# Elementwise work moved from GPSIMD to VectorE across the weight and FFN stages, with lane rates and pauses retuned

A Trainium2 kernel in Tile, reviewed for correctness before it was run.

## The reference

~~~python
import math
import jax, jax.numpy as jnp
from jax import lax
import numpy as np
D_MODEL = 1024
BATCH = 1
SEQ = 2048
DEPTH = 1
D_MIX = D_MODEL
HEAD_DIM = 64
N_Q_HEADS = 8
N_KV_HEADS = 2
Q_PER_KV = N_Q_HEADS // N_KV_HEADS
D_ATTN = N_Q_HEADS * HEAD_DIM
D_CONV = D_MIX - D_ATTN
CONV_WIDTH = 31
WINDOW = 128
BLOCK = 128
N_BUCKETS = 32
MAX_EXACT = N_BUCKETS // 2
MAX_DISTANCE = 128
D_FF = int(math.ceil(8 * D_MODEL / 3 / 256) * 256)
EPS = 1e-6
D_Q = N_Q_HEADS * HEAD_DIM
D_KV = N_KV_HEADS * HEAD_DIM
D_IN = D_Q + 2 * D_KV + 2 * D_CONV
kernel_name = "hymba_conformer_swa_sink_hybrid"
def rms_norm(x, g):
    xf = x.astype(jnp.float32)
    y = xf * lax.rsqrt(jnp.mean(xf * xf, axis=-1, keepdims=True) + EPS)
    return (y * g.astype(jnp.float32)).astype(x.dtype)
def layer_norm(x, g, b):
    xf = x.astype(jnp.float32)
    mu = jnp.mean(xf, axis=-1, keepdims=True)
    var = jnp.mean(jnp.square(xf - mu), axis=-1, keepdims=True)
    y = (xf - mu) * lax.rsqrt(var + EPS)
    return (y * g.astype(jnp.float32) + b.astype(jnp.float32)).astype(x.dtype)
def t5_causal_bucket(dist):
    is_small = dist < MAX_EXACT
    d = jnp.maximum(dist, 1).astype(jnp.float32)
    large = MAX_EXACT + (jnp.log(d / MAX_EXACT) / math.log(MAX_DISTANCE / MAX_EXACT)
                         * (N_BUCKETS - MAX_EXACT)).astype(jnp.int32)
    large = jnp.minimum(large, N_BUCKETS - 1)
    return jnp.where(is_small, dist, large)
def conformer_conv(u, conv_dw, conv_dw_b, conv_ln_g, conv_ln_b, w_conv_pw):
    a, gate = jnp.split(u, 2, axis=-1)
    h = a * jax.nn.sigmoid(gate)
    h = lax.conv_general_dilated(
        h, conv_dw[:, None, :].astype(h.dtype), window_strides=(1,),
        padding=[(CONV_WIDTH - 1, 0)],
        dimension_numbers=("NWC", "WIO", "NWC"),
        feature_group_count=D_CONV) + conv_dw_b
    h = jax.nn.silu(layer_norm(h, conv_ln_g, conv_ln_b))
    return h @ w_conv_pw
def sliding_window_attention(q, k, v, attn_sinks, rel_bias):
    B, S = q.shape[0], q.shape[1]
    nb = S // BLOCK
    qb = q.reshape(B, nb, BLOCK, N_KV_HEADS, Q_PER_KV, HEAD_DIM)
    pad = ((0, 0), (BLOCK, 0), (0, 0), (0, 0))
    kp, vp = jnp.pad(k, pad), jnp.pad(v, pad)
    def band(t):
        prev = t[:, :S].reshape(B, nb, BLOCK, N_KV_HEADS, HEAD_DIM)
        cur = t[:, BLOCK:].reshape(B, nb, BLOCK, N_KV_HEADS, HEAD_DIM)
        return jnp.concatenate([prev, cur], axis=2)
    kb, vb = band(kp), band(vp)
    scale = 1.0 / math.sqrt(HEAD_DIM)
    s = jnp.einsum("bnqhgd,bnkhd->bnhgqk", qb, kb).astype(jnp.float32) * scale
    qi = jnp.arange(BLOCK)[:, None]
    kj = jnp.arange(2 * BLOCK)[None, :]
    dist = qi + BLOCK - kj
    in_band = (dist >= 0) & (dist < WINDOW)
    bucket = t5_causal_bucket(jnp.maximum(dist, 0))
    bias = rel_bias.astype(jnp.float32)[bucket]
    bias = jnp.transpose(bias, (2, 0, 1)).reshape(N_KV_HEADS, Q_PER_KV, BLOCK, 2 * BLOCK)
    blk = jnp.arange(nb)[:, None, None]
    valid = in_band[None] & ((blk > 0) | (kj[None] >= BLOCK))
    s = jnp.where(valid[None, :, None, None], s + bias, -jnp.inf)
    sink = attn_sinks.astype(jnp.float32).reshape(N_KV_HEADS, Q_PER_KV, 1, 1)
    m = jnp.maximum(jnp.max(s, axis=-1, keepdims=True), sink)
    p = jnp.exp(s - m)
    denom = jnp.sum(p, axis=-1, keepdims=True) + jnp.exp(sink - m)
    p = (p / denom).astype(v.dtype)
    o = jnp.einsum("bnhgqk,bnkhd->bnqhgd", p, vb)
    return o.reshape(B, S, N_Q_HEADS * HEAD_DIM)
def setup_inputs(seed: int = 0) -> dict:
    key = jax.random.key(seed)
    ks = jax.random.split(key, 20)
    f = jnp.float32
    nrm = lambda k, shp, sc: jax.random.normal(k, shp, f) * sc
    gain = lambda k, n: 1.0 + 0.05 * jax.random.normal(k, (n,), f)
    return {
        "x": jax.random.normal(ks[0], (BATCH, SEQ, D_MODEL), f),
        "mix_pre_g": gain(ks[1], D_MODEL),
        "mix_post_g": gain(ks[2], D_MODEL),
        "ffn_pre_g": gain(ks[3], D_MODEL),
        "ffn_post_g": gain(ks[4], D_MODEL),
        "w_in": nrm(ks[5], (D_MODEL, D_IN), D_MODEL ** -0.5),
        "conv_dw": nrm(ks[6], (CONV_WIDTH, D_CONV), CONV_WIDTH ** -0.5),
        "conv_dw_b": nrm(ks[7], (D_CONV,), 0.02),
        "conv_ln_g": gain(ks[8], D_CONV),
        "conv_ln_b": nrm(ks[9], (D_CONV,), 0.02),
        "w_conv_pw": nrm(ks[10], (D_CONV, D_CONV), D_CONV ** -0.5),
        "attn_sinks": nrm(ks[11], (N_Q_HEADS,), 0.5),
        "rel_bias": nrm(ks[12], (N_BUCKETS, N_Q_HEADS), 0.5),
        "w_out": nrm(ks[13], (D_MIX, D_MODEL), D_MIX ** -0.5),
        "w_gate": nrm(ks[14], (D_MODEL, D_FF), D_MODEL ** -0.5),
        "w_up": nrm(ks[15], (D_MODEL, D_FF), D_MODEL ** -0.5),
        "w_down": nrm(ks[16], (D_FF, D_MODEL), D_FF ** -0.5),
    }
def reference(x, mix_pre_g, mix_post_g, ffn_pre_g, ffn_post_g, w_in, conv_dw, conv_dw_b,
              conv_ln_g, conv_ln_b, w_conv_pw, attn_sinks, rel_bias, w_out,
              w_gate, w_up, w_down):
    B, S, _ = x.shape
    h = x
    for _layer in range(DEPTH):
        hn = rms_norm(h, mix_pre_g)
        proj = hn @ w_in
        q = proj[..., :D_Q].reshape(B, S, N_Q_HEADS, HEAD_DIM)
        k = proj[..., D_Q:D_Q + D_KV].reshape(B, S, N_KV_HEADS, HEAD_DIM)
        v = proj[..., D_Q + D_KV:D_Q + 2 * D_KV].reshape(B, S, N_KV_HEADS, HEAD_DIM)
        u = proj[..., D_Q + 2 * D_KV:]
        attn_out = sliding_window_attention(q, k, v, attn_sinks, rel_bias)
        conv_out = conformer_conv(u, conv_dw, conv_dw_b, conv_ln_g, conv_ln_b, w_conv_pw)
        mixed = jnp.concatenate([attn_out, conv_out], axis=-1) @ w_out
        h = h + rms_norm(mixed, mix_post_g)
        hn = rms_norm(h, ffn_pre_g)
        ff = (jax.nn.silu(hn @ w_gate) * (hn @ w_up)) @ w_down
        h = h + rms_norm(ff, ffn_post_g)
    return h
_drawn_inputs = setup_inputs
def setup_inputs(seed=0):
    import zlib
    import numpy as np
    out = dict(_drawn_inputs(seed))
    spreads = {}
    factors = {'conv_ln_b': 3.676, 'attn_sinks': 8.0}
    for name, (base, spread) in spreads.items():
        noise = np.random.default_rng([zlib.crc32(name.encode()), seed]).standard_normal(out[name].shape)
        drawn = base * np.exp(spread * noise) if base else spread * noise
        out[name] = __import__('jax').numpy.asarray(drawn.astype(out[name].dtype))
    for name, factor in factors.items():
        out[name] = (out[name] * factor).astype(out[name].dtype)
    return out
~~~

## The kernel before

This version passed the check below.

Parts that the change does not touch are left out, as marked.

~~~python
import math
from contextlib import ExitStack, contextmanager
import numpy as np
import concourse.bacc as bacc
import concourse.bass as bass
import concourse.tile as tile
from concourse import bass_utils, mybir
from concourse._compat import with_exitstack
from concourse.masks import make_identity
F32 = mybir.dt.float32
F32R = mybir.dt.float32r
BF16 = mybir.dt.bfloat16
I8 = mybir.dt.int8
I32 = mybir.dt.int32
AF = mybir.ActivationFunctionType
ALU = mybir.AluOpType
PSUM = bass.MemoryType.PSUM
DRAM = bass.MemoryType.DRAM
S = 2048
D = 1024
DFF = 2816
P = 128
T = 512
NT = S // T
KC = D // P
NF = DFF // P
TAPS = 31
HALO = TAPS - 1
EPS = 1e-6
AHEAD_OF_ALL = 1 << 20
NEG = -1e30
@with_exitstack
def layer_kernel(ctx, tc, x, xT, cols, rows, sinks, relb, onehot, w_in, w_pw, w_out, w_gate, w_up, w_down, out):
    nc = tc.nc
    ctx.enter_context(nc.allow_non_contiguous_dma(reason="broadcast and skewed constant loads"))
    cst = ctx.enter_context(tc.tile_pool(name="cst", bufs=1))
    sb = ctx.enter_context(tc.tile_pool(name="sb", bufs=1))
    ps = ctx.enter_context(tc.tile_pool(name="ps", bufs=1, space=PSUM))
    dr = ctx.enter_context(tc.tile_pool(name="dr", bufs=1, space=DRAM))
# ... lines 40 to 44 left out
    BUFS = dict(x=4, p=4, wx=1, gb=2, hl=8, ql=4, chl=5, mid=4, mb=2, fa=4, at=2, fc=5, glu=2, yt=1, raw=2, w=6, vd=2, wz=2)
    def t_(tag, shape, dt=F32):
        return sb.tile(list(shape), dt, tag=tag, name=nm(tag), bufs=BUFS[tag])
# ... lines 48 to 53 left out
    def sm(n, dt=F32):
        kind = "A" if lab[0][0] == "G" else lab[0][0]
        return sb.tile([P, 8], dt, tag="sm" + kind, name=nm("sm"), bufs={"C": 8, "W": 4}.get(kind, 16))[:, 0:n]
    def bank(tag, bufs):
        return ps.tile([P, T], F32, tag=tag, name=nm(tag), bufs=bufs)
# ... lines 59 to 61 left out
    act = nc.scalar.activation
    paced = [False]
    pace = {"main": None, "tied": None}
    def dve(op):
        def emit(*args, **kw):
# ... lines 67 to 69 left out
            elif pace["main"] is not None and pace["main"] is not pace["tied"]:
                tc.add_manual_dep(
# ... lines 72 to 81 left out
    vts = dve(nc.vector.tensor_scalar)
    ptt = nc.gpsimd.tensor_tensor
    inlane = [False]
    lead_pe = [None]
    def mat(*args, **kw):
# ... lines 87 to 99 left out
    def behind(r, others):
        for x in others:
            if x is not None:
                tc.add_manual_dep(
# ... lines 104 to 108 left out
    def tied(r):
        if lead_pe[0] is not None and lead_pe[0] is not r:
            after_first(lead_pe[0], r)
        return r
    later = []
    def defer(n, emit):
        later.append([n, emit])
    def run_later():
        for item in later:
            item[0] -= 1
        while later and later[0][0] <= 0:
            later.pop(0)[1]()
    def split_w(raw, tag, low=None, made=False, on_pool=True):
        w = tag if not isinstance(tag, str) else hl(tag)
        if made:
            nc.sync.dma_start(w[:, 1].bitcast(F32), low)
        act(w[:, 0], raw, AF.Copy)
        if not made:
            (ptt if on_pool else vtt)(w[:, 1], raw, w[:, 0].bitcast(F32), ALU.subtract)
            if low is not None:
                (nc.gpsimd if on_pool or lab[0][0] == "W" else nc.sync).dma_start(low, w[:, 1].bitcast(F32))
        return w
    def weight(src, low, made, raw=None, on_pool=True):
        if raw is None:
            raw = t_("raw", (P, 2, T))
            nc.sync.dma_start(raw, src)
        return [split_w(raw[:, n], "w", low[n], made, on_pool) for n in range(2)]
    def kweight(u, made, raw=None):
        hs = weight(w_in[u].rearrange("p (a b) -> p a b", a=2), lo_in[u], made, raw, u < TAPS0)
        return [(hs[k // 4][:, 0, (k % 4) * P : (k % 4 + 1) * P], hs[k // 4][:, 1, (k % 4) * P : (k % 4 + 1) * P]) for k in range(KC)]
    def rsqrt(ssq, n, mean_over, beside_taps=True):
        v = sm(n)
        y = sm(n)
        t = sm(n)
        vts(v, ssq, 1.0 / mean_over, EPS, ALU.mult, ALU.add)
        vts(y.bitcast(I32), v.bitcast(I32), 1, None, ALU.logical_shift_right)
        vts(y.bitcast(I32), y.bitcast(I32), -1, 0x5F3759DF, ALU.mult, ALU.add)
        for _ in range(3):
            if beside_taps:
                ptt(t, y, y, ALU.mult)
                ptt(t, t, v, ALU.mult)
                nc.gpsimd.tensor_scalar(t, t, -0.5, 1.5, ALU.mult, ALU.add)
                ptt(y, t, y, ALU.mult)
            else:
                vtt(t, y, y, ALU.mult)
                stt(t, v, -0.5, t, ALU.mult, ALU.mult)
                stt(y, t, 1.5, y, ALU.add, ALU.mult)
        return y
    def rsqrt_one(a, b):
        v, y, w, vs = (sm(1) for _ in range(4))
        stt(v, a, EPS, b, ALU.add, ALU.add)
        vts(y.bitcast(I32), v.bitcast(I32), 1, None, ALU.logical_shift_right)
        vts(y.bitcast(I32), y.bitcast(I32), -1, 0x5F3759DF, ALU.mult, ALU.add)
        vts(vs, v, -(2.0**-13), None, ALU.mult)
        for f, d in ((v, -3.0), (v, -12.0), (vs, 3 * 2.0**-5)):
            stt(w, y, f, y, ALU.mult, ALU.mult)
            stt(y, w, d, y, ALU.add, ALU.mult)
        return y
    def after_first(first, r):
        tc.add_manual_dep(
# ... lines 169 to 180 left out
    lo_in = dr.tile([2 * KC - 2, 2, P, T], F32, name="lo_in")
    lo_out = dr.tile([2, KC, P, T], F32, name="lo_out")
    ident = cst.tile([P, P], F32, name="ident")
    make_identity(nc, ident)
    NCOL = cols.shape[1]
    colt = cst.tile([P, NCOL], F32, name="colt")
    nc.sync.dma_start(colt, cols)
    w0 = t_("raw", (P, 2, T))
    x0 = []
    for i in range(4):
        xt = f4("x", (P, 2, T))
        for j in range(2):
            if i == 0:
                nc.sync.dma_start(w0[:, j], w_in[0, :, j * T : (j + 1) * T])
            nc.sync.dma_start(xt[:, j], xT[2 * i + j, :, 0:T])
        x0.append(xt)
    ones = cst.tile([P, 1], F32, name="ones")
# ... lines 198 to 206 left out
    lnh = cst.tile([P, 8], F32, name="lnh")
    vts(lnh, colt[:, 20:28], 0.5, None, ALU.mult)
    snk = cst.tile([P, 8], F32, name="snk")
    nc.sync.dma_start(snk, sinks.partition_broadcast(P))
    nsnk = cst.tile([P, 8], F32, name="nsnk")
    vts(nsnk, snk, -1.0, None, ALU.mult)
    mixT = dr.tile([KC, P, S], F32, name="mixT")
    h_scr = dr.tile([S, D], F32, name="h_scr")
    w_join = dr.tile([4, P, D], F32, name="w_join")
    neg = cst.tile([P, 1], F32, name="neg")
    nc.vector.memset(neg, NEG)
    upper = cst.tile([P, P], I8, name="upper")
# ... lines 219 to 222 left out
    kz = cst.tile([P, 2, P + T], F32R, name="kz")
    nc.gpsimd.memset(kz[:, :, 0:P].bitcast(F32), 0.0)
    junk = cst.tile([P, D], BF16, name="junk")
    vtok = cst.tile([P, 5, P], F32, name="vtok")
    glu_scr = dr.tile([4, P, S], F32, name="glu_scr")
    hn_scr = dr.tile([S, D], F32, name="hn_scr")
    y_scr = dr.tile([4, P, S], F32, name="y_scr")
# ... lines 230 to 264 left out
    def norm_x(t, xs, acc):
# ... lines 266 to 269 left out
        else:
            o = bank_of()
            for s in range(4):
                mat(o[:, s : s + 1], acc[:, s * P : (s + 1) * P], ones, start=True, stop=True)
            r = rsqrt(o[:, 0:4], 4, D, False)
        dg = f2("gb")
        for s in range(4):
# ... lines 277 to 285 left out
    def split_x(t, xs, rb, ks):
        lab[0] = f"A{t}"
        hn = []
        for k in ks:
            xk = xs[k // 2][:, k % 2]
            hk = hl(TGA[t][k])
            if rb is None:
                act(hk[:, 0], xk, AF.Copy, scale=g_pre[:, k : k + 1])
                stt(hk[:, 1], xk, g_pre[:, k : k + 1], hk[:, 0].bitcast(F32), ALU.mult, ALU.subtract)
            else:
                stt(xk, xk, g_pre[:, k : k + 1], rb, ALU.mult, ALU.mult)
                act(hk[:, 0], xk, AF.Copy)
                vtt(hk[:, 1], xk, hk[:, 0].bitcast(F32), ALU.subtract)
            hn.append(hk)
        return hn
    def stage_a(t, hn, before_kv, hooks, post=None):
        L = f"A{t}"
# ... lines 303 to 317 left out
        def glu(c, og, oa):
# ... lines 319 to 329 left out
            if post:
                (ptt if 2 * c < TAPS0 else vtt)(g, g, rb, ALU.mult)
            nc.sync.dma_start(glu_scr[c, :, t * T : (t + 1) * T], g)
            started.add(f"g{t}{c}")
# ... lines 334 to 363 left out
        act(kz[:, 0, P:], ok, AF.Copy)
        vtt(kz[:, 1, P:], ok, kz[:, 0, P:].bitcast(F32), ALU.subtract)
        yield 5.2
        step(8)
# ... lines 368 to 376 left out
        for i in range(4):
# ... lines 378 to 386 left out
            if post:
                qt = f2("fa")
                stt(qt, oq, 0.125, rb, ALU.mult, ALU.mult)
                act(qi[:, 0], qt, AF.Copy)
                vtt(qi[:, 1], qt, qi[:, 0].bitcast(F32), ALU.subtract)
            else:
                act(qi[:, 0], oq, AF.Copy, scale=0.125)
                stt(qi[:, 1], oq, 0.125, qi[:, 0].bitcast(F32), ALU.mult, ALU.subtract)
            q.append(qi)
            yield 5.2
            step(10 + i)
        qs[t] = q
    def stage_b(t):
        L = f"B{t}"
# ... lines 401 to 451 left out
        def back(b):
# ... lines 453 to 455 left out
            if not first:
                lab[0] = L
                vd = t_("vd", (P, P))
                vtt(vd, vtok[:, b], vtok[:, b + 1], ALU.subtract)
            for g in range(2):
                lab[0] = L
                hs = slice(4 * g, 4 * g + 4)
                vtt(pr[:, hs], pr[:, hs], rd[:, hs].unsqueeze(2).to_broadcast([P, 4, P]), ALU.mult)
                pg = f4("p", (P, 2, T))
                o = tr()
# ... lines 466 to 524 left out
    def stage_taps(t):
        L = f"C{t}"
# ... lines 527 to 537 left out
    def stage_tail(t):
        L = f"C{t}"
# ... lines 540 to 551 left out
    def conv_tail(t, yt):
        L = f"C{t}"
# ... lines 554 to 583 left out
    def stage_join():
# ... lines 585 to 597 left out
        for k in range(4):
            for n in range(2):
                lab[0] = "J0"
                right.append(split_w(raws[k][:, n], "mid" if k < 2 else "chl", on_pool=False))
            yield JS
            load(k + 2)
            yield JS
        for mp in range(2):
            lab[0] = "J0"
            pair_ = t_("yt", (P, 2, 2, T), F32R)
            left = [split_w(raws[4 + mp][:, m], pair_[:, m], on_pool=False).rearrange("p a (k c) -> p a k c", c=P) for m in range(2)]
            yield 2
            for m in range(2):
# ... lines 611 to 620 left out
    def stage_x():
        lab[0] = "X0"
        rel = cst.tile([32, 8], F32, name="rel")
# ... lines 624 to 630 left out
        b_scr = dr.tile([8, 2 * P], F32, name="b_scr")
# ... lines 632 to 675 left out
    def stage_w(w, spill, G, atag, htag, mtag, bank_of, norm=None):
        L = f"W{w}"
        lab[0] = L
        acc = [f4(atag) for _ in range(4)]
        def acts(gi, ms=None):
            aa = []
            for m in ms or load(gi):
                a = hl(htag)
                act(a[:, 0], m, AF.Copy)
                vtt(a[:, 1], m, a[:, 0].bitcast(F32), ALU.subtract)
                aa.append([a])
            return aa
# ... lines 688 to 700 left out
        for gi in range(KC // G):
            aa = nxt
            for n in range(2):
# ... lines 704 to 706 left out
                        ld.until(f"C{w}")
                        lab[0] = L
                    rows_next = load(gi + 1)
                if n == 1 and gi + 1 < KC // G:
                    nxt = acts(gi + 1, rows_next)
                src = w_out[2 * gi : 2 * gi + 2] if gi < 2 else w_join[2 * gi - 4 : 2 * gi - 2]
                ws = weight(src[:, :, n * T : (n + 1) * T].rearrange("c p t -> p c t"),
                            lo_out[n, 2 * gi : 2 * gi + 2], w > 0, on_pool=False)
                yield from block_half(acc, list(zip(aa, ws)), n, gi == 0, L, bank_of)
        tail = norm_w(w, spill, acc, mtag, gb)
        if norm:
            norm(tail)
        else:
            yield from tail
    w_tsum = dr.tile([4, 4, P, T], F32, name="w_tsum")
    lo_tsum = dr.tile([4, 4, P, T], F32, name="lo_tsum")
    OWN = {0: (0, 0), 1: (1, 0), 6: (1, 1)}
    SUM = {2: 1, 3: 2, 4: 3, 5: 0}
    def stage_wsums():
        for k in range(4):
            lab[0] = "W9"
            t, u = f4("wz", (P, 2, T)), f4("wz", (P, 2, T))
            for to, src in ((t, w_out[k]), (u, w_join[k])):
                tied(nc.sync.dma_start(to, src.rearrange("p (a b) -> p a b", a=2)))
            yield 5
            b11, b12, b21, b22 = t[:, 0], t[:, 1], u[:, 0], u[:, 1]
            for to, o, p_, q_ in ((0, b11, b12, b11), (2, b12, b22, b12), (1, b22, b22, b11), (3, b21, b21, b22)):
                lab[0] = "W9"
                ptt(o, p_, q_, ALU.subtract)
                nc.gpsimd.dma_start(w_tsum[to, k], o)
                yield 1
    def stage_ws(w, norm=None):
        L = f"W{w}"
        lab[0] = L
        if w == 2:
            acc = [f4("mid") for _ in range(4)]
        else:
            pair_ = t_("yt", (P, 4, 4 * P)).rearrange("p (a b) t -> p a (b t)", a=2)
            acc = [f4("wz"), f4("wz"), pair_[:, 0], pair_[:, 1]]
        def half(c, h):
            m = t_("chl", (P, 2, T))
            nc.sync.dma_start(
                m.rearrange("p a (b t) -> p (a b) t", b=2),
                mixT[4 * c : 4 * c + 4, :, w * T + 2 * P * h : w * T + 2 * P * (h + 1)].rearrange("c p t -> p c t"),
            )
            return m
        m11, m12, m21, m22 = (half(c, h) for h in range(2) for c in range(2))
        gb = load_gb(0)
        raws, wops, aops = {}, {}, {}
        def load(q):
            if q < 14:
                lab[0] = L
                i, kp = q // 2, q % 2
                ks = slice(2 * kp, 2 * kp + 2)
                if i in OWN:
                    c, n = OWN[i]
                    cs = slice(n * T, (n + 1) * T)
                    src, low = (w_join if c else w_out)[ks, :, cs], [lo_out[n, 4 * c + 2 * kp + m] for m in range(2)]
                else:
                    src, low = w_tsum[SUM[i], ks], [lo_tsum[SUM[i], 2 * kp + m] for m in range(2)]
                raw = t_("raw", (P, 2, T))
                nc.sync.dma_start(raw, src.rearrange("c p t -> p c t"))
                raws[q] = raw, low, i in OWN or w == 3
        def split(q):
            if q < 14:
                lab[0] = L
                raw, low, made = raws.pop(q)
                wops[q] = [split_w(raw[:, m], "w", low[m], made, False) for m in range(2)]
        def operand(i, m):
            lab[0] = L
            aops[i] = []
            for kp in range(2):
                a = split_f(m[:, kp], hl("ql"))
                lo(m[:, kp], a, False)
                aops[i].append(a)
        load(0)
# ... lines 783 to 790 left out
        vtt(s1, m21, m22, ALU.add)
        vtt(m21, m11, m21, ALU.subtract)
        vtt(m11, s1, m11, ALU.subtract)
        yield 1.0
        lab[0] = L
        operand(1, m12)
        vtt(m12, m12, m11, ALU.subtract)
        late = {1: m11, 2: m21, 3: m22, 4: s1, 5: m12}
        banks = [tr() for _ in range(2)]
        for i in range(7):
            for j in range(2):
                o = banks[j]
                for kp in range(2):
# ... lines 804 to 821 left out
                    if kp:
# ... lines 823 to 828 left out
                            act(o, c12, AF.Copy)
                        elif i == 2:
                            nc.vector.tensor_copy(c12, o)
                        elif i == 3:
                            vtt(c22, o, c12, ALU.subtract)
                        elif i == 4:
                            nc.vector.tensor_copy(c21, o)
                            act(o, c12, AF.Copy)
                        elif i == 5:
                            vtt(c22, c22, o, ALU.add)
                        else:
                            act(c12, o, AF.Copy)
                    yield 1.3
        tail = norm_w(w, True, acc, "at", gb)
        if norm:
            norm(tail)
        else:
            yield from tail
    def norm_w(w, spill, acc, mtag, gb):
        L = f"W{w}"
        lab[0] = L
        gb = gb or load_gb(0)
        ssq = sm(4)
        for s in range(4):
            act(junk, acc[s], AF.Square, accum_out=ssq[:, s : s + 1])
            yield 0.5
            lab[0] = L
        r = rsqrt(ssq, 4, D, w < 3)
        yield 3
        lab[0] = L
        ssq2 = sm(4)
        for s in range(4):
            lab[0] = L
            post_scale(acc[s], gb, r[:, s : s + 1])
            r0 = w * T + s * P
            if s == (2 if mtag == "fa" else 0):
                xt = f4("wx")
                nc.sync.dma_start(xt, x[r0 : r0 + P])
                vtt(acc[s], xt, acc[s], ALU.add)
            else:
                for n in range(2):
                    cs = slice(n * T, (n + 1) * T)
                    xt = f2(mtag if s == 1 or w > 1 else "fc" if w else "fa")
                    nc.sync.dma_start(xt, x[r0 : r0 + P, cs])
                    vtt(acc[s][:, cs], xt, acc[s][:, cs], ALU.add)
            nc.sync.dma_start(h_scr[r0 : r0 + P], acc[s])
            act(junk, acc[s], AF.Square, accum_out=ssq2[:, s : s + 1])
            yield 5.0
        lab[0] = L
        r2 = rsqrt(ssq2, 4, D, w < 3)
        yield 3
        lab[0] = L
        for s in range(4):
            for n in range(2):
                cs = slice(n * T, (n + 1) * T)
                act(acc[s][:, cs], acc[s][:, cs], AF.Copy, scale=r2[:, s : s + 1])
            if spill:
                r0 = w * T + s * P
                nc.scalar.dma_start(hn_scr[r0 : r0 + P], acc[s])
            yield 0.8
            lab[0] = L
        hns[w] = acc
    hns = {}
    def load_cols(w, k, tag):
        t = f2(tag, (P, 4, P))
        nc.sync.dma_start(t, hn_scr[w * T : (w + 1) * T, k * P : (k + 1) * P].rearrange("(s p) c -> p s c", p=P))
        return t
    def split_f(x, w):
        act(w[:, 0], x, AF.Copy)
        return w
    def lo(x, w, on_pool):
        (ptt if on_pool else vtt)(w[:, 1], x, w[:, 0].bitcast(F32), ALU.subtract)
    OPTAG = {
        0: dict(B11=["x"] * 4, B21=["hl"] * 4, T1=["mid", "mid", "mb", "mb"], T2=["ql"] * 4, T3=["p"] * 4,
                T4=["yt", "yt", "mid", "mid"], B22=["hl"] * 4),
        2: dict(B11=["ql"] * 4, B21=["mid"] * 4, T1=["hl"] * 4, T2=["hl"] * 4, T3=["x"] * 4,
                T4=["yt", "yt", "mb", "mb"], B22=["p"] * 4),
    }
    COLTAG = {0: ["fc", "at", "fc", "at"], 2: ["fc", "at", "fc", "at"]}
# ... lines 908 to 923 left out
    def stage_h_plain(ws, ops, n, off):
        L = f"H{ws[0]}"
        for k in range(4):
# ... lines 927 to 932 left out
            act(o[:, 0], u, AF.Copy)
            lo(u, o, False)
            yield 2.0
    def stage_h_sums(ws, ops):
        L = f"H{ws[0]}"
        spare = {}
        for k in range(4):
# ... lines 940 to 953 left out
            lab[0] = L
            stt(r[:, 0], b12, g1, own[0], ALU.mult, ALU.subtract)
            stt(t[:, 0], b22, g2, r[:, 0], ALU.mult, ALU.subtract)
            stt(r[:, 1], b22, g2, r[:, 1], ALU.mult, ALU.subtract)
            stt(b[:, 1], b22, g2, b[:, 0].bitcast(F32), ALU.mult, ALU.subtract)
            vtt(t[:, 1], own[1], t[:, 0], ALU.subtract)
            yield 3
            for n, x in (("T1", r[:, 0]), ("T2", t[:, 0]), ("T3", r[:, 1]), ("T4", t[:, 1])):
                lab[0] = L
                o = op_tile(ws, ops, n, k, spare)
                act(o[:, 0], x, AF.Copy)
                lo(x, o, False)
                yield 0.8
    STEPS = [("A", "A11", "B11"), ("C", "S1", "T1"), ("B", "S2", "T2"), ("A", "A12", "B21"),
             ("B", "S3", "T3"), ("C", "S4", "B22"), ("B", "A22", "T4")]
    MATS = [(src, pr) for pr in range(NF // 2) for src in (w_gate, w_up)]
# ... lines 970 to 976 left out
    def stage_pre(ws, ops, mid, keep):
        PRE, two = PRES[ws[0]], TWO[ws[0]]
        L = f"F{ws[0]}"
# ... lines 980 to 983 left out
        def load(q):
            if q < len(seq) and q % 2 == 0:
                lab[0] = L
                m, half = seq[q]
                raw = t_("raw", (P, 2, T))
                for j in range(2):
                    src, pr = MATS[m + j]
                    nc.sync.dma_start(raw[:, j], src[2 * pr][:, half * T : (half + 1) * T])
                    raws[q + j] = raw[:, j]
        def stored(q):
            return q == len(seq) or q < len(seq) and seq[q][1] and seq[q][0] < two
# ... lines 995 to 999 left out
        def split(q):
            if q < len(seq):
                lab[0] = L
                raw = raws.pop(q)
                wops[q] = split_f(raw, hl("w"))
                lo(raw, wops[q], False)
        def seed(q):
            if q < len(seq) and stored(q):
# ... lines 1008 to 1044 left out
    early = {}
    def stage_p1(ws, ops, mid, keep):
        PRE = PRES[ws[0]]
        L = f"F{ws[0]}"
        raws = {}
        todo = []
        for m in range(len(MATS)):
            st = [1, 2, 4, 5, 6] if m < PRE else list(range(7))
            todo += [(m, j, i, len(st)) for j, i in enumerate(st)]
        def loads(m):
            if m < len(MATS):
                lab[0] = L
                src, pr = MATS[m]
                r0 = t_("raw", (P, 2, T))
                nc.sync.dma_start(r0, src[2 * pr].rearrange("p (a b) -> p a b", a=2))
                r1 = t_("chl", (P, 2, T))
                nc.sync.dma_start(r1, src[2 * pr + 1].rearrange("p (a b) -> p a b", a=2))
                raws[m] = dict(A11=r0[:, 0], A12=r0[:, 1], A21=r1[:, 0], A22=r1[:, 1])
        def sums(m):
            if m < len(MATS):
                lab[0] = L
                r = raws[m]
                s12 = t_("chl", (P, 2, T))
                r["S1"], r["S2"] = s12[:, 0], s12[:, 1]
                vtt(r["S1"], r["A21"], r["A22"], ALU.add)
                vtt(r["S2"], r["S1"], r["A11"], ALU.subtract)
                s34 = t_("chl", (P, 2, T))
                r["S3"], r["S4"] = s34[:, 0], s34[:, 1]
                tt = vtt if ws[0] else ptt
                tt(r["S3"], r["A11"], r["A21"], ALU.subtract)
                tt(r["S4"], r["A12"], r["S2"], ALU.subtract)
        wops = {}
        kept = {}
        def split(q):
            if q < len(todo):
                m, j, i, n = todo[q]
                lab[0] = L
                wops[q] = split_f(raws[m][STEPS[i][1]], hl("w"))
                lo(raws[m][STEPS[i][1]], wops[q], ws[0] and i in POOL_LO)
        def fetch(m):
            if m < PRE:
                lab[0] = L
                kept[m] = f2("gb")
                nc.sync.dma_start(kept[m], keep[m])
        loads(0)
        sums(0)
        for q in range(AHEAD):
            split(q)
        loads(1)
        kept[0] = early.pop(ws[0])
        sg = {}
        for q, (m, j, i, nst) in enumerate(todo):
            pre = m < PRE
            gate = MATS[m][0] is w_gate
            pr = MATS[m][1]
            run_later()
            split(q + AHEAD)
# ... lines 1102 to 1106 left out
            if j == 0:
                bk = {}
                if not gate:
                    blocks = {}
                    if pre:
                        blocks[3] = f2("fa")
                        nc.sync.dma_start(blocks[3], mid[0, pr])
                if pre:
                    bk["B"] = mm()
# ... lines 1116 to 1120 left out
            product(o, wops.pop(q), ops[bn], first)
            if i == 0:
                bk["B"] = mm()
                act(bk["B"], o, AF.Copy)
            elif i == 1:
                y5 = f2("gb")
                act(y5, o, AF.Copy)
            elif i == 2:
                x2 = f2("at")
                act(x2, o, AF.Copy)
            else:
                v = {4: y5, 5: x2}.get(i, o)
                if v is not o:
                    vtt(v, v, o, ALU.add)
                if gate:
                    s = f2("fa")
                    act(s, v, AF.Silu)
                    sg[i] = s
                else:
                    s = sg.pop(i)
                    vtt(s, s, v, ALU.mult)
                    blocks[i] = s
                    if i in (3, 4, 6):
                        nc.sync.dma_start(mid[{3: 0, 4: 4, 6: 1}[i], pr], s)
                    if i == 5:
                        a11, a22, a21 = blocks[3], blocks[4], s
                        for to, o_, p_, op, q_ in ((5, a22, a21, ALU.add, a22), (3, a21, a11, ALU.subtract, a21),
                                                   (2, a11, a22, ALU.subtract, a11)):
                            (ptt if ws[0] else vtt)(o_, p_, q_, op)
                            defer(2, lambda a=mid[to, pr], o_=o_: tied(nc.sync.dma_start(a, o_)))
                    if i == 6:
                        (ptt if ws[0] else vtt)(s, s, blocks[3], ALU.subtract)
                        defer(2, lambda a=mid[6, pr], s=s: tied(nc.sync.dma_start(a, s)))
            if j == nst - 4:
                sums(m + 1)
            if j == 1:
                fetch(m + 1)
            if j == nst - 1:
                loads(m + 2)
            yield 2.76
        run_later()
        run_later()
    def stage_tsums(td):
        L = "G0"
        for pr in range(NF // 2):
            lab[0] = L
            wx = f4("wx", (P, 2, T))
            b = [wx[:, 0], wx[:, 1], f2("fc"), f2("fc")]
            for i, (f, n) in enumerate(((0, 0), (0, 1), (1, 0), (1, 1))):
                tied(nc.sync.dma_start(b[i], w_down[2 * pr + f, :, n * T : (n + 1) * T]))
            yield 5
            b11, b12, b21, b22 = b
            for to, o, p_, q_ in ((0, b11, b12, b11), (2, b12, b22, b12), (1, b22, b22, b11), (3, b21, b21, b22)):
                lab[0] = L
                vtt(o, p_, q_, ALU.subtract)
                nc.sync.dma_start(td[to, pr], o)
                yield 1
    def finish(L, gb, jobs, pool=True):
        lab[0] = L
        n_ = len(jobs)
# ... lines 1181 to 1198 left out
    def stage_p2(ws, am, td, last=False):
        L = f"G{ws[0]}"
# ... lines 1201 to 1210 left out
        def load(i):
            if i < len(steps):
# ... lines 1213 to 1221 left out
                if pr % 2 == 0:
                    rb = t_("raw" if last else "mb", (P, 2, T))
                    for j in range(min(2, npr - pr)):
                        nc.sync.dma_start(rb[:, j], source(ty, pr + j))
                        rawb[i + j] = rb[:, j]
        def split(i):
            if i < len(steps):
                lab[0] = L
                b = split_f(rawb[i], hl(("ql" if i >= len(steps) - 4 else "w") if last else "hl"))
                lo(rawb.pop(i), b, False)
                a = split_f(rawa[i], hl("hl"))
                lo(rawa.pop(i), a, False)
                opsd[i] = a, b
        def chain(i, b, start, stop):
            a, w = opsd[i]
            ah, al = a[:, 0, ss(b)], a[:, 1, ss(b)]
            for z, (p_, q_) in enumerate(((ah, w[:, 0]), (ah, w[:, 1]), (al, w[:, 0]))):
                mat(banks[b], p_, q_, start=start and z == 0, stop=stop and z == 2, skip_group_check=True)
        kept = {}
        def home(name, tag, b):
# ... lines 1242 to 1254 left out
        def scale_even(h):
            for b in (2 * h, 2 * h + 1):
                lab[0] = L
                c = home("c11", "x", b)
                act(junk[:, 0:T], c, AF.Square, scale=D**-0.5, accum_out=sse[:, b : b + 1])
                ptt(c, c, gbs[0], ALU.mult)
                yield 4.0
        def after(ty, b):
# ... lines 1263 to 1273 left out
            elif ty == 3:
                vtt(home("p7", "x", b), o, home("x2", "p", b), ALU.subtract)
                if b == 3:
                    for n in range(2):
# ... lines 1278 to 1293 left out
            elif not last:
                copy(b, home("c12", "p", b), o)
                if b % 2:
                    lf.add(f"E{ws[0]}.{b}", finish(L, gbs, [
                        (rows_of(j, 0), (home("c11", "x", j), home("c12", "p", j))) for j in (b - 1, b)], False))
        LAST = 6 if last else 0
        nn = len(steps) - LAST
# ... lines 1301 to 1326 left out
        for b in range(4):
            lab[0] = L
            for i in range(nn, len(steps)):
                chain(i, b, False, i == len(steps) - 1)
            ssq = sm(1)
            act(junk[:, 0:T], banks[b], AF.Square, scale=D**-0.5, accum_out=ssq)
# ... lines 1333 to 1345 left out
    class Lane:
        def __init__(self, rate, lag):
# ... lines 1348 to 1352 left out
            self.done = {}
            self.hold = lambda: False
        def add(self, name, gen, needs=None):
            self.items.append((name, gen, needs))
        def pump(self, dt):
# ... lines 1358 to 1360 left out
            while self.items and self.credit > 0:
# ... lines 1362 to 1372 left out
                    self.credit = 0.0 if c is None else self.credit - c
                except StopIteration:
                    self.done[name] = clk[0]
                    self.items.pop(0)
                tc.cur_priority = p0
                paced[0] = False
                inlane[0] = False
        def until(self, name):
            while name not in self.done:
                assert self.items, name
                n, gen, needs = self.items[0]
                assert not needs or needs(), n
                was = inlane[0]
                inlane[0] = True
                for c in gen:
                    assert c is not None
                inlane[0] = was
                self.done[n] = clk[0]
                self.items.pop(0)
    RC0, RC1, RC2, RC3, RW0, RW, RB, LC = 0.7, 1.1, 0.4, 0.9, 1.7, 1.25, 0.8, 100
    TAPS0 = 6
    NWARM = 9
    FILL = (2, 2, 2, 2, 2, 1, 0, 0)
    CS = 10
    YC = 3
    YP = 1.5
    YL, YL2 = 12, 20
    RT = 0.36
    RP = 0.9
    NS = 12
    AHEAD = 3
    PRES = {0: 20, 2: 16}
    TWO = {0: 0, 2: 0}
    POOL_LO = (3, 6)
    PRE_S0, PRE_S2 = 22, 16
    H1, H2, H3, H4 = 0, 4, 7, 11
    NH = 24
    JL, JS = 10, 2
    lb = Lane(RB, 0)
    lc = Lane(RC0, LC)
    lw = Lane(RW0, 0)
    lk = Lane(2.0, 0)
    lf = Lane(1.2, 0)
    lh = Lane(1.2, 0)
    lt = Lane(RT, 0)
    ld = Lane(2.0, 0)
    lz = Lane(0.3, 0)
    lanes = [lz, lb, lc, lk, lw, ld, lf, lh, lt]
    lh.rates = {"N1": 1.2, "S0": 0.9, "H0": 1.2}
    lc.rates = {"T0": RC0, "T1": RC1, "T2": RC2, "T3": RP}
    lw.rates = {"W0": RW0, "C2": RW, "W2": RW, "C3": RW, "W3": RW}
    def run(gen):
        for c in gen:
            clk[0] += c
            for lane in lanes:
                lane.pump(c)
    def mark(gen, name):
        for c in gen:
            yield c
            started.add(name)
    lb.add("X", stage_x(), lambda: "x1" in started)
    lw.add("W0", stage_w(0, True, 2, "x", "hl", "fa", mm), lambda: "A3" in started and "J" in ld.done)
    TGA = [["hl"] * 8, ["mid"] * 4 + ["chl"] * 4, ["hl"] * 8, ["mid"] * 4 + ["hl"] * 4]
# ... lines 1436 to 1455 left out
                hn_a[t] += split_x(t, xa[t][0], xa[t][2], range(4, KC))
            def h0(t=t + 1):
                row_norms([t] if t == 1 else [2, 3], "p" if t == 1 else "hl")
            def h2(t=t + 1):
                xa[t] += [rn[t], norm_x(t, xa[t][0], rn[t])]
                next(xa[t][2])
            if t == 0:
                hooks = {2: h1, 4: h0, 8: h2, 10: h3, 11: h4, 12: h5}
            elif t == 1:
                hooks = {0: h1, 2: h0, 7: h2, 9: h3, 10: h4, 11: h5}
            else:
                hooks = {H1: h1, H2: h2, H3: h3, H4: h4}
        run(mark(stage_a(t, hn_a[t], (lambda: lb.until(f"B{t-1}")) if t else (lambda: None), hooks,
                         None if t else norm_x(0, x0, sum_squares(0, x0))), f"A{t}"))
        lb.add(f"B{t}", stage_b(t))
        if t == 2:
            hn_a[t + 1] += split_x(t + 1, xa[t + 1][0], xa[t + 1][2], range(4, KC))
    lw.until("W0")
    mids = [dr.tile([7, NF // 2, P, T], F32, name=f"mids{i}") for i in range(2)]
    hT = [dr.tile([KC, P, T], F32, name=f"hT{i}") for i in range(2)]
    td = dr.tile([4, NF // 2, P, T], F32, name="td")
    keeps = [dr.tile([PRES[2 * i], P, T], F32, name=f"keeps{i}") for i in range(2)]
    ws, ops = (0, 1), {}
    for n, off in (("B11", 0), ("B21", 4)):
        lh.add(n + ".0", stage_h_plain(ws, ops, n, off), lambda: since(lw, "W0", NH))
    run(stage_w(1, True, 2, "mid", "hl", "at", mm, norm=lambda g: lh.add("N1", g)))
    lc.hold = lambda: "S0" not in lh.done
    lh.add("S0", stage_h_sums(ws, ops), lambda: f"P0.{PRE_S0}" in started and "B3" in lb.done)
    run(stage_pre(ws, ops, mids[0], keeps[0]))
    lt.add("TS", stage_tsums(td))
    lz.add("WS", stage_wsums())
    run(stage_p1(ws, ops, mids[0], keeps[0]))
    lt.until("TS")
    lz.until("WS")
    lc.until("T2")
    lc.rates["T3"] = RC3
    ws, ops = (2, 3), {}
    lk.add("C2", stage_tail(2))
    lk.add("C3", stage_tail(3), lambda: since(lc, "T3", CS))
    lw.add("W2", stage_ws(2, norm=lambda g: lh.add("N2", g)), lambda: "C2" in lk.done)
    lw.add("W3", stage_ws(3, norm=lambda g: lh.add("N3", g)), lambda: "C3" in lk.done)
    lw.add("B11.2", stage_h_plain(ws, ops, "B11", 0))
    run(stage_p2((0, 1), mids[0], td))
    lh.until("N3")
    lh.add("B21.2", stage_h_plain(ws, ops, "B21", 4), lambda: since(lh, "N3", NS))
    lh.add("S2", stage_h_sums(ws, ops), lambda: f"P2.{PRE_S2}" in started)
    run(stage_pre(ws, ops, mids[1], keeps[1]))
    lf.until("E0.3")
    run(stage_p1(ws, ops, mids[1], keeps[1]))
    run(stage_p2(ws, mids[1], td, True))
def _bucket_onehot():
    d = np.arange(P)
    df = np.maximum(d, 1).astype(np.float32)
    large = 16 + (np.log(df / np.float32(16)) / np.float32(math.log(8)) * np.float32(16)).astype(np.int32)
    bucket = np.where(d < 16, d, np.minimum(large, 31))
    oh = np.zeros((32, 2 * P), np.float32)
    i = np.arange(2 * P - 1)
    oh[bucket[(P - 1 - i) % P], i] = 1.0
    return oh
def kernel(x, mix_pre_g, mix_post_g, ffn_pre_g, ffn_post_g, w_in, conv_dw, conv_dw_b,
# ... lines 1516 to 1530 left out
    units += [pair(i) for i in range(4)]
    wi = f(w_in)[:, np.concatenate(units)]
    def kblocks(w):
        n = w.shape[1] // P
# ... lines 1535 to 1537 left out
    args = [
# ... lines 1539 to 1544 left out
        ("onehot", _bucket_onehot()),
        ("w_in", kblocks(wi)),
        ("w_pw", cc(wp)),
        ("w_out", cc(wo.reshape(KC, P, D))),
# ... lines 1549 to 1551 left out
    ]
    nc = bacc.Bacc("TRN2", target_bir_lowering=False, num_devices=1, dynamic_dma_scratch_size=2048)
    aps = [nc.dram_tensor(n, a.shape, F32, kind="ExternalInput").ap() for n, a in args]
    out = nc.dram_tensor("out", (S, D), F32, kind="ExternalOutput").ap()
# ... lines 1556 to 1561 left out
~~~

## The change

The change takes elementwise subtractions off GPSIMD and gives them to VectorE: the `w_in` low parts, the `w_out` weight sums, and the Strassen-Winograd sums and low parts of the FFN. GPSIMD is slower on two-input ops and shares SBUF ports with VectorE. To make room, the weight-sum lane starts one stage earlier, the last conv-tap pass in the first FFN runs at a lower rate, and the norm stages pause longer while the inverse square root runs on GPSIMD.

~~~diff
--- before.py
+++ after.py
@@ -133,9 +133,9 @@
             raw = t_("raw", (P, 2, T))
             nc.sync.dma_start(raw, src)
         return [split_w(raw[:, n], "w", low[n], made, on_pool) for n in range(2)]
     def kweight(u, made, raw=None):
-        hs = weight(w_in[u].rearrange("p (a b) -> p a b", a=2), lo_in[u], made, raw, u < TAPS0)
+        hs = weight(w_in[u].rearrange("p (a b) -> p a b", a=2), lo_in[u], made, raw, False)
         return [(hs[k // 4][:, 0, (k % 4) * P : (k % 4 + 1) * P], hs[k // 4][:, 1, (k % 4) * P : (k % 4 + 1) * P]) for k in range(KC)]
     def rsqrt(ssq, n, mean_over, beside_taps=True):
         v = sm(n)
         y = sm(n)
@@ -731,9 +731,9 @@
             yield 5
             b11, b12, b21, b22 = t[:, 0], t[:, 1], u[:, 0], u[:, 1]
             for to, o, p_, q_ in ((0, b11, b12, b11), (2, b12, b22, b12), (1, b22, b22, b11), (3, b21, b21, b22)):
                 lab[0] = "W9"
-                ptt(o, p_, q_, ALU.subtract)
+                vtt(o, p_, q_, ALU.subtract)
                 nc.gpsimd.dma_start(w_tsum[to, k], o)
                 yield 1
     def stage_ws(w, norm=None):
         L = f"W{w}"
@@ -853,9 +853,9 @@
             act(junk, acc[s], AF.Square, accum_out=ssq[:, s : s + 1])
             yield 0.5
             lab[0] = L
         r = rsqrt(ssq, 4, D, w < 3)
-        yield 3
+        yield 9
         lab[0] = L
         ssq2 = sm(4)
         for s in range(4):
             lab[0] = L
@@ -875,9 +875,9 @@
             act(junk, acc[s], AF.Square, accum_out=ssq2[:, s : s + 1])
             yield 5.0
         lab[0] = L
         r2 = rsqrt(ssq2, 4, D, w < 3)
-        yield 3
+        yield 9
         lab[0] = L
         for s in range(4):
             for n in range(2):
                 cs = slice(n * T, (n + 1) * T)
@@ -1069,9 +1069,9 @@
                 vtt(r["S1"], r["A21"], r["A22"], ALU.add)
                 vtt(r["S2"], r["S1"], r["A11"], ALU.subtract)
                 s34 = t_("chl", (P, 2, T))
                 r["S3"], r["S4"] = s34[:, 0], s34[:, 1]
-                tt = vtt if ws[0] else ptt
+                tt = vtt
                 tt(r["S3"], r["A11"], r["A21"], ALU.subtract)
                 tt(r["S4"], r["A12"], r["S2"], ALU.subtract)
         wops = {}
         kept = {}
@@ -1145,12 +1145,12 @@
                     if i == 5:
                         a11, a22, a21 = blocks[3], blocks[4], s
                         for to, o_, p_, op, q_ in ((5, a22, a21, ALU.add, a22), (3, a21, a11, ALU.subtract, a21),
                                                    (2, a11, a22, ALU.subtract, a11)):
-                            (ptt if ws[0] else vtt)(o_, p_, q_, op)
+                            vtt(o_, p_, q_, op)
                             defer(2, lambda a=mid[to, pr], o_=o_: tied(nc.sync.dma_start(a, o_)))
                     if i == 6:
-                        (ptt if ws[0] else vtt)(s, s, blocks[3], ALU.subtract)
+                        vtt(s, s, blocks[3], ALU.subtract)
                         defer(2, lambda a=mid[6, pr], s=s: tied(nc.sync.dma_start(a, s)))
             if j == nst - 4:
                 sums(m + 1)
             if j == 1:
@@ -1397,14 +1397,14 @@
     YC = 3
     YP = 1.5
     YL, YL2 = 12, 20
     RT = 0.36
-    RP = 0.9
+    RP = 0.36
     NS = 12
     AHEAD = 3
     PRES = {0: 20, 2: 16}
     TWO = {0: 0, 2: 0}
-    POOL_LO = (3, 6)
+    POOL_LO = ()
     PRE_S0, PRE_S2 = 22, 16
     H1, H2, H3, H4 = 0, 4, 7, 11
     NH = 24
     JL, JS = 10, 2
@@ -1480,11 +1480,11 @@
         lh.add(n + ".0", stage_h_plain(ws, ops, n, off), lambda: since(lw, "W0", NH))
     run(stage_w(1, True, 2, "mid", "hl", "at", mm, norm=lambda g: lh.add("N1", g)))
     lc.hold = lambda: "S0" not in lh.done
     lh.add("S0", stage_h_sums(ws, ops), lambda: f"P0.{PRE_S0}" in started and "B3" in lb.done)
+    lz.add("WS", stage_wsums())
     run(stage_pre(ws, ops, mids[0], keeps[0]))
     lt.add("TS", stage_tsums(td))
-    lz.add("WS", stage_wsums())
     run(stage_p1(ws, ops, mids[0], keeps[0]))
     lt.until("TS")
     lz.until("WS")
     lc.until("T2")
~~~

## The check

The check is the build for the chip, then a run in the instruction-level simulator with its race detector on. The run must end, and the outputs must be finite and agree with the reference within bounds. The ways it can end:

A. it passes
B. a data race: two accesses to the same memory (SBUF, PSUM or DRAM) that nothing orders, a PSUM bank conflict among them
C. a semaphore race: a wait that different increments can meet, or an increment or clear that is not ordered with a wait and can change what the wait sees
D. deadlock or hang: instructions wait on each other for ever, whether the build finds the cycle, the simulator stops, or the run times out
E. NaN or inf turns up in an output or on the way
F. wrong values: finite, but they differ from the reference by more than the check allows
G. a read of memory that was never written or still holds another tile's data, or an access out of bounds
H. the build refuses the kernel: no space, an operand or instruction that the hardware rules do not allow, or a check of the builder such as low-precision accumulation
I. the chip stops the program with an error

## The review, before the run

**Arithmetic.** Every `ptt` to `vtt` swap keeps its operands and op. In `stage_wsums` the in-place chain still runs in order: b11 becomes b12-b11, b12 becomes b22-b12, b22 becomes b22-b11(new), and b21 becomes b21-b22(new). The `i == 5` chain in `stage_p1` is also unchanged. `POOL_LO = ()` makes `ws[0] and i in POOL_LO` falsy, so `lo` takes `vtt`. All operands are SBUF tiles over 128 partitions from partition 0, so there is no mixed-quadrant input. Safe.

**kweight.** Passing `False` selects `vtt` and sends `low` through `nc.sync`. Units at or above `TAPS0` already took this path. `lo_in` is a Tile-tracked DRAM tile, so the later `made` reads are ordered. The `raw` and `w` slot counts do not change. Safe.

**Earlier WS lane.** `w_join` is complete, because W0 requires `"J" in ld.done` and `lw.until("W0")` has run. `wz` has 2 slots and each trip takes two tiles. All uses of one trip are traced before the next trip allocates. The other visible user, `acc = [f4("wz"), f4("wz"), ...]` in W3, is created after `lz.until("WS")`. The work is 4 × (5 + 4) = 36 units at 0.3, about 120 units, which fits in pre plus p1. The stores stay on `nc.gpsimd.dma_start(w_tsum[to, k], o)` and Tile makes them wait on VectorE.

**Deadlock.** The new `vtt` calls go through the `dve` wrapper and may gain manual edges. Those edges should run from instructions already traced to later ones. In p1, apart from the low parts that `POOL_LO` moves, the added main ops sit directly behind existing main ops (`S2`, `vtt(s, s, v, ALU.mult)`). The visible lane code in p1 does not touch `chl`, so a slot cycle through the sums looks unlikely. The tags `stage_taps` uses are not shown, so T3 running further into p2 leaves some risk.

**Small tiles.** `norm_w` takes `sm` tiles labelled W with 4 slots: ssq, v, y, t, then ssq2, v, y, t. The second y is first written after all four `post_scale` calls, which are the last readers of the first y. Longer yields do not change that order, and N1, N2 and N3 are serial in `lh`.

**T3 at 0.36.** p1 has 20×5 + 2×7 = 114 steps of 2.76, about 315 units. At roughly 75 units of tap work, T3 ends near the end of p1. Any remainder runs at `RC3` = 0.9, at worst about 85–100 units into p2. C3 and W3 then need about 60 more. p2 has 77 steps of about 2.6 units, about 200. W3 should therefore finish before `lh.until("N3")`, whose `assert self.items` would otherwise stop the build. The margin looks adequate.

**N1 and S0.** N1 grows from about 31 to 43 units, about 36 at rate 1.2. S0 waits for `P0.22`, about 60 units into pre, and is in the same lane behind N1. The order holds and S0 should still fit before p1.

**Least trusted place.** `lw.add("B11.2", stage_h_plain(ws, ops, "B11", 0))` has no `needs`. It appears to read `hn_scr` rows of tile 2 through `load_cols`, and N2 writes those rows from the separate lane `lh`. Nothing shown ties the two except pace.
- N2 emits its last store after 2+9+20+9+2.4 = 42.4 units. Before the change this was 30.4 units.
- W3, which runs between W2 and B11.2, yields 28×1.3 = 36.4, plus 1.0, plus whatever the omitted setup yields. At rate 1.25 that is 30 plus the setup.
- If C3 is ready when W2 ends, the slack is near zero. A load traced before the store would read unwritten DRAM.
- Setup yields that wait on the loads, and a later C3 from the slower T3, both push W3 back and restore slack.

This cannot be closed from the visible lines, but the two retunings move in compensating directions.

**PSUM, shapes, space.** No bank, tag size, buffer count or matmul flag changes.

A 0.64, B 0.03, C 0.01, D 0.09, E 0.06, F 0.03, G 0.06, H 0.07, I 0.01

Forecast: A.

## The result

The version produced NaN or inf.

~~~text
NonfiniteError: hn_scr_114 has 65536 nan elements, 100%
~~~

## The repair

A later version passed the same check. Against the failing version:

~~~diff
--- before.py
+++ after.py
@@ -1488,19 +1488,19 @@
     lt.until("TS")
     lz.until("WS")
     lc.until("T2")
     lc.rates["T3"] = RC3
     ws, ops = (2, 3), {}
     lk.add("C2", stage_tail(2))
     lk.add("C3", stage_tail(3), lambda: since(lc, "T3", CS))
     lw.add("W2", stage_ws(2, norm=lambda g: lh.add("N2", g)), lambda: "C2" in lk.done)
     lw.add("W3", stage_ws(3, norm=lambda g: lh.add("N3", g)), lambda: "C3" in lk.done)
-    lw.add("B11.2", stage_h_plain(ws, ops, "B11", 0))
+    lw.add("B11.2", stage_h_plain(ws, ops, "B11", 0), lambda: "N2" in lh.done)
     run(stage_p2((0, 1), mids[0], td))
     lh.until("N3")
     lh.add("B21.2", stage_h_plain(ws, ops, "B21", 4), lambda: since(lh, "N3", NS))
     lh.add("S2", stage_h_sums(ws, ops), lambda: f"P2.{PRE_S2}" in started)
     run(stage_pre(ws, ops, mids[1], keeps[1]))
     lf.until("E0.3")
     run(stage_p1(ws, ops, mids[1], keeps[1]))
     run(stage_p2(ws, mids[1], td, True))
 def _bucket_onehot():
~~~

## Why

**What the message names.** `hn_scr_114` is the DRAM tile `hn_scr`, and 65536 elements is the size of one `load_cols` read. That call reads `hn_scr[w * T : (w + 1) * T, k * P : (k + 1) * P]`, which is 512 × 128 = 65536. A store from `norm_w` has a different size: `hn_scr[r0 : r0 + P]` is 128 × 1024 = 131072. At 100% NaN, none of the four 128-row strips under the read held finite data.

**Which read.** Lanes decide the order in which code is traced, and Tile takes its dependencies from that order. A load traced before a store has no producer to wait for. At most, the store is made to wait for the load.
- W0 has no `norm`, so it emits its stores inline, and the `.0` loads wait on `since(lw, "W0", NH)`.
- `B21.2` waits on N3, which follows N2 in `lh`. `S0` and `S2` also stand in `lh`, behind the norms queued there before them.
- `lw.add("B11.2", stage_h_plain(ws, ops, "B11", 0))` has no `needs`. It stands in `lw` behind W3, while N2, which stores tile 2's rows, runs in `lh`. Only pace kept it after N2.

**How the pace changed.** Before its first `hn_scr` store, N2 yields 4 × 0.5 + 3 + 4 × 5 + 3 = 28 units in the old version. With both pauses at 9 it yields 40.

N2 is queued when W2's products end, and W3 can start at the same point. W3's visible yields are 28 × 1.3 + 1.0 = 37.4, or 29.9 at 1.25. The longer pauses put the first store 12 units later in N2, so the first load, which fell after the first store before the change, falls ahead of it now. The load then reads DRAM that was never written, which the simulator fills with NaN.

**The repair.** Its one changed line adds `lambda: "N2" in lh.done` to B11.2. `done` is set when N2's generator ends, after its last store has been traced. The loads are then traced after all four stores, and Tile can order them by a real read-after-write. This cures the fault, because the order no longer depends on rates. It also rules out N2 having stored computed NaN, since a start condition would not mend that.

**What has no part in it.** The repair undoes nothing in the change. The `ptt` to `vtt` swaps, the `kweight` argument and `POOL_LO = ()` alter no yield, so they do not move the trace order of these lanes. The earlier `lz.add("WS", ...)` concerns `w_tsum`, and no visible line connects it with `hn_scr`. `RP = 0.36` can only delay T3, and through C3 delay W3, which would give N2 more time.

**Not settled.** The body of `stage_h_plain`, most of `Lane.pump` and W3's setup yields are left out. The exact clock gap is therefore not worked out. Undoing only the two pauses, with RP left at 0.36, was not run.

## On a chip

The harm would be real: the load is issued with nothing making it wait for N2's store, so the B11 operand of tiles 2 and 3 would be built from whatever the DRAM buffer held, and the output could be wrong without any error. This rests on the code and the traced order; no chip run is shown.

## The review in hindsight

The review found the place and the mechanism. It wrote that B11.2 "has no `needs`" and that "A load traced before the store would read unwritten DRAM." It then gave E only 0.06 and chose A.

The step that went wrong is "the two retunings move in compensating directions." Its own figures already pointed the other way. N2's last store moved from 30.4 to 42.4 units, while W3's own yields did not change. That takes 12 of N2's units off the margin, yet the review called it "slack is near zero."

The compensation was assumed. `RP` delays W3 only if C3 is still unfinished when W2 ends. The review had itself estimated that "T3 ends near the end of p1", which may leave C3 time to finish while W2 runs, and in that case nothing would be compensated.

Comparing the neighbours would also have helped before any run. `B21.2` carries a condition on N3 and the `.0` loads carry one on W0. Of these loads, only B11.2 had no condition and relied on timing, and this change lengthened the very stage it relied on.

## What to carry to other kernels

When code is traced from several paced generators, a reader in one lane and its writer in another need an explicit ordering, such as a start condition, because Tile derives its dependencies from the order in which accesses were traced. When a change alters a yield or a rate, list every cross-lane pair without such a condition and compare the writer's and the reader's clocks before and after. Where the visible numbers turn negative, do not count on unseen delays to restore the margin. Matching a tool's element count against the access shapes quickly narrows down which load or store it names.
